# A change to a kernel

A Trainium2 kernel in Tile. Each change is traced through the code before it is run; then its result is given, and at the end why.

## The inputs

From the reference program:

~~~python
D_MODEL = 1024
BATCH = 1
SEQ = 256
DEPTH = 2
DEC_BATCH = 8
DEC_SEQ = 4
PAST_LEN = 1024
PAGE_SIZE = 128
N_BRANCH = 4
BRANCH_W = D_MODEL // 4
NORM_EPS = 1e-6
A_BLOCKS = 4
A_BLOCK_W = BRANCH_W // A_BLOCKS
A_CONV_W = 4
A_C = 8.0
B_HEAD = 64
B_HEADS = BRANCH_W // B_HEAD
B_DECAY_LORA = 64
B_AAA_LORA = 64
B_GATE_LORA = 128
B_GN_EPS = 64e-5
B_SPLITS = (BRANCH_W, BRANCH_W, BRANCH_W, B_DECAY_LORA, B_AAA_LORA, B_GATE_LORA)
B_COLS = BRANCH_W * 3 + B_DECAY_LORA + B_AAA_LORA + B_GATE_LORA
C_HEADS = 4
C_EXPAND = 128
C_VDIM = BRANCH_W // C_HEADS
C_FDIM = C_HEADS * C_EXPAND
C_CHUNK = 64
D_HEADS = 4
D_HEAD = BRANCH_W // D_HEADS
D_PATTERNS = ((128, 1), (512, 4), (2048, 16))
D_WIN_MAX = 2048
D_QBLOCK = 128
ROPE_THETA = 10000.0
NEG_INF = -1e30
D_FF = 3 * D_MODEL
FFN_CONV_W = 3
N_IN = 2 * BRANCH_W + B_COLS + 2 * C_FDIM + 5 * BRANCH_W + N_BRANCH * D_MODEL
kernel_name = 'hybrid_rglru_rwkv7_hgrn2_dilated_step'
~~~

The reference program's inputs, by name, type and shape:

~~~text
x_prompt: float32 [1, 256, 1024]
x_sample: float32 [8, 4, 1024]
state_a_h: float32 [2, 8, 256]
state_a_conv: float32 [2, 8, 3, 256]
state_b_wkv: float32 [2, 8, 4, 64, 64]
state_b_shift: float32 [2, 8, 1024]
state_c_s: float32 [2, 8, 4, 128, 64]
cache_d_k: float32 [2, 8, 1024, 4, 64]
cache_d_v: float32 [2, 8, 1024, 4, 64]
state_ffn_conv: float32 [2, 8, 2, 3072]
norm1_g: float32 [2, 1024]
w_in: float32 [2, 1024, 7936]
a_conv_w: float32 [2, 4, 256]
a_conv_b: float32 [2, 256]
a_gx_w: float32 [2, 4, 64, 64]
a_gx_b: float32 [2, 256]
a_ga_w: float32 [2, 4, 64, 64]
a_ga_b: float32 [2, 256]
a_lambda: float32 [2, 256]
b_mu: float32 [2, 1024]
b_w0: float32 [2, 256]
b_w2: float32 [2, 64, 256]
b_a0: float32 [2, 256]
b_a2: float32 [2, 64, 256]
b_g2: float32 [2, 128, 256]
b_k_k: float32 [2, 256]
b_k_a: float32 [2, 256]
b_r_k: float32 [2, 4, 64]
b_ln_w: float32 [2, 256]
b_ln_b: float32 [2, 256]
c_lb: float32 [2, 512]
c_norm_g: float32 [2, 64]
w_branch: float32 [2, 4, 256, 1024]
w_out: float32 [2, 1024, 1024]
norm2_g: float32 [2, 1024]
ffn_w_gate: float32 [2, 1024, 3072]
ffn_w_up: float32 [2, 1024, 3072]
ffn_conv_w: float32 [2, 3, 3072]
ffn_conv_b: float32 [2, 3072]
ffn_w_down: float32 [2, 3072, 1024]
final_norm_g: float32 [1024]
~~~

## The kernel

This version passes the check below. Parts that the changes do not touch are left out, as marked.

~~~python
from contextlib import ExitStack
import numpy as np
import concourse.bass as bass
import concourse.tile as tile
from concourse import mybir
from concourse._compat import with_exitstack
F32 = mybir.dt.float32
F32R = mybir.dt.float32r
U8 = mybir.dt.uint8
AF = mybir.ActivationFunctionType
ALU = mybir.AluOpType
AX = mybir.AxisListType
PSUM = bass.MemoryType.PSUM
ADD, SUB, MUL, MAX = ALU.add, ALU.subtract, ALU.mult, ALU.max
P = 128
DM = 1024
KT = DM // P
TP = 256
NB = 8
TS = 4
NS = NB * TS
N = TP + NS
L = 2
NF = 24
EPS = 1e-6
GN_EPS = 64e-5
WDEC = float(np.exp(-0.5)) * 0.5
TINY = 2.0 ** -60
NEG = -1e30
PARAMS = [
# ... lines 31 to 34 left out
POFF, NPV = {}, 0
# ... lines 36 to 38 left out
CONSTS = [
# ... lines 40 to 43 left out
COFF, NCST = {}, 0
# ... lines 45 to 47 left out
MASKS = [("u1", 64), ("u2", 64), ("u4", 64), ("u8", 64), ("u16", 64), ("u32", 64),
         ("b1", 32), ("l2", 32), ("l4", 32), ("l8", 32), ("l16", 32), ("s1d", 32), ("us", 128), ("ui", 128),
         ("sus", 32), ("sui", 32), ("s1", 32), ("s2", 32), ("sdg", 32)]
MOFF, NMSK = {}, 0
# ... lines 52 to 54 left out
def _constants():
    c = np.zeros((P, NCST), np.float32)
    more = {}
    def put(name, v):
        c[:, COFF[name]:COFF[name] + v.shape[1]] = v
# ... lines 60 to 62 left out
    put("id4", np.tile(np.eye(32), (4, 1)))
# ... lines 64 to 67 left out
    put("rst", np.tile(r, (P, 1)))
    def bias(d):
        n = (d <= 128).astype(int) + ((d % 4 == 0) & (d <= 512)) + ((d % 16 == 0) & (d <= 2048))
        n = np.where(d >= 0, n, 0)
        return np.where(n > 0, np.log(np.maximum(n, 1)), NEG)
# ... lines 73 to 82 left out
    more["rope"] = np.tile(np.stack([np.cos(ang), np.sin(ang)], axis=1), (4, 1, 1))
    put("vexp", (np.arange(NB)[None] == ((i % NS) // TS)[:, None]).astype(np.float32))
    m = np.zeros((P, NMSK), np.float32)
    def putm(name, v):
        m[:, MOFF[name]:MOFF[name] + v.shape[1]] = v
    s, t = i[:, None] % 64, np.arange(64)[None]
    for w in (1, 2, 4, 8, 16, 32):
        def half(a, b):
            return (a // (2 * w) == b // (2 * w)) & (a % (2 * w) < w) & (b % (2 * w) >= w)
# ... lines 92 to 100 left out
    same = s // TS == t // TS
# ... lines 102 to 108 left out
def dkeys():
    p = np.arange(512)
    return np.concatenate([p[p % 16 < 4], np.arange(512, 1024)])
TAGS = {"w": (4096, 3), "h": (4096, 3), "l": (4096, 3), "th": (1152, 8), "tp": (1152, 24), "y": (1152, 5), "yb": (1152, 4),
        "tmp": (1152, 4), "rs": (1152, 1), "a": (1280, 10), "b": (1152, 20), "kb": (2048, 10), "c2": (2688, 10), "kc": (2048, 7),
        "sm": (512, 8)}
BANKS = {"pm": 3, "xb": 2, "xc": 3}
GAP = {"B": 2, "S": 0, "C": 1, "D": 1, "E": 3}
STEPS = 4
PROJ = {"A": (2, 3, 0, 1),
# ... lines 119 to 121 left out
ORDER = "pA pB pC g0 g2 pD g1 g3"
@with_exitstack
def trunk(ctx, tc, I, O):
    nc = tc.nc
    V, G, S = nc.vector, nc.gpsimd, nc.scalar
    cp = ctx.enter_context(tc.tile_pool(name="cp", bufs=1))
    sb = ctx.enter_context(tc.tile_pool(name="sb", bufs=1))
    ps = ctx.enter_context(tc.tile_pool(name="ps", bufs=1, space=PSUM))
    uid = [0]
    def nm(s):
        uid[0] += 1
        return f"{s}{uid[0]}"
    def R(shape, tag, dt=F32):
        size, bufs = TAGS[tag]
        assert int(np.prod(shape[1:])) * 4 <= size, (shape, tag)
        return sb.tile(shape, dt, name=nm(tag), tag=tag, bufs=bufs)
    def T(tag, w=N, dt=F32):
        return R([P, w], tag, dt)
    def X(tag):
        return ps.tile([P, 512], F32, name=nm(tag), tag=tag, bufs=BANKS[tag])
    def fl(t):
        return t.rearrange("p a b -> p (a b)")
    def mm(o, a, b, start=True, stop=True):
        return nc.tensor.matmul(o, a, b, start=start, stop=stop)
    def tr(o, i):
        nc.tensor.transpose(o, i, ident)
    def act(o, i, f, **kw):
        S.activation(o, i, f, **kw)
    def lnexp():
        load = tc.keep_in_program_order(S.preload_act_table_set("natural_log_exp_and_others"))
        return tc.issue_after(load.ins)
    def tt(e, o, a, b, op):
        e.tensor_tensor(o, a, b, op)
    def stt(o, a, s, b, op0, op1):
        V.scalar_tensor_tensor(o, a, s, b, op0, op1)
    def ts(o, a, s1, op0, s2=None, op1=None, e=None):
        if op1 is None:
            (e or V).tensor_scalar(o, a, s1, None, op0)
        else:
            (e or V).tensor_scalar(o, a, s1, s2, op0, op1)
    def bc(ap, axis, shape):
        return ap.unsqueeze(axis).to_broadcast(shape)
    x = cp.tile([P, KT, N], F32, name="x")
    pv = cp.tile([P, L, NPV], F32, name="pv")
    cst = cp.tile([P, NCST], F32, name="cst")
    msk = cp.tile([P, NMSK], U8, name="msk")
# ... lines 168 to 170 left out
    for dst, src, k in ((x, I["xT"], 0), (early, I["w1"][0, 2], 0), (x, I["xT"], 2), (x, I["xT"], 4),
                        (early, I["w1"][0, 2], 4), (x, I["xT"], 6)):
        k = slice(k, k + (2 if dst is x else 4))
        nc.sync.dma_start(dst[:, k], src[:, k])
    ones = cp.tile([P, P], F32, name="ones")
    V.memset(ones, 1.0)
    rones = cp.tile([P, P], F32R, name="rones")
    V.tensor_copy(rones, ones)
    few = cp.tile([P, 4], F32, name="few")
# ... lines 180 to 182 left out
    def load_constants():
        nc.gpsimd.dma_start(cst, I["cst"])
        t = R([P, 2, P], "c2")
        nc.gpsimd.dma_start(t, I["blk"])
        act(blk, t, AF.Copy)
        for a in range(0, NMSK, 640):
            b = min(a + 640, NMSK)
            t = T("c2", b - a)
            nc.gpsimd.dma_start(t, I["msk"][:, a:b])
            G.tensor_copy(msk[:, a:b], t)
    def C(name, a=0, b=None):
        w = dict(CONSTS)[name]
        return cst[:, COFF[name] + a:COFF[name] + (w if b is None else b)]
    def M(name):
        return msk[:, MOFF[name]:MOFF[name] + dict(MASKS)[name]]
    def Mn(name, n):
        return bc(M(name), 1, [P, n, dict(MASKS)[name]])
    ident = C("ident")
    blk = cp.tile([P, 2, P], F32R, name="blk")
    bones, cent = blk[:, 0], blk[:, 1]
    qb = cp.tile([P, 2, 8, 32], F32, name="qb")
    qn = cp.tile([P, 2, P], F32, name="qn")
    zs = cp.tile([P, 5, NS], F32, name="zs")
    for t in (qb, qn, zs):
        G.memset(t, 0.0)
    der = cp.tile([P, L, 32], F32, name="der")
    DOFF = {n: 2 * i for i, n in enumerate(["hgx", "hga", "sn", "sp", "hw0", "ha0", "ka5", "ka1"])}
    DOFF.update(lb=16, om=20, no=24)
    def pcol(l, name, j=0):
        o = POFF[name] + j
        return pv[:, l, o:o + 1]
    def dcol(l, name, j=0):
        o = DOFF[name] + j
        return der[:, l, o:o + 1]
    def pgrp(name, n):
        return pv[:, :, POFF[name]:POFF[name] + n]
    def dgrp(name, n):
        return der[:, :, DOFF[name]:DOFF[name] + n]
    def derive():
# ... lines 222 to 224 left out
        lam = cp.tile([P, 8, L, 2], F32, name="lam")
# ... lines 226 to 241 left out
        lbt = cp.tile([P, 5, 4], F32, name="lbt")
# ... lines 243 to 258 left out
    def chunk(src, raw=None):
        n = (raw if src is None else src).shape[1]
        if raw is None:
            raw = R([P, n, P], "w")
            nc.sync.dma_start(raw, src)
        hi, lo = R([P, n, P], "h", F32R), R([P, n, P], "l", F32R)
        act(hi, raw, AF.Copy)
        tt(V, lo, raw, hi, SUB)
        return hi, lo
    def prod(o, w, k0, acts, start=True, stop=True):
        hi, lo = w
        n = len(acts)
        for i, (ah, al) in enumerate(acts):
            k = k0 + i
            mm(o, hi[:, k], ah, start=start and i == 0, stop=False)
            mm(o, hi[:, k], al, start=False, stop=False)
            mm(o, lo[:, k], ah, start=False, stop=stop and i == n - 1)
    turn = [0]
    def PM(free=False):
        turn[0] += 1
        return X("xc" if free and turn[0] % 2 else "pm")[:, :N]
    def split(tags, src, scale=None, eng=None):
        h, lo = tags() if callable(tags) else (T(tags, dt=F32R), T(tags, dt=F32R))
        if scale is None:
            act(h, src, AF.Copy)
            tt(eng or V, lo, src, h, SUB)
        else:
            act(h, src, AF.Copy, scale=scale)
            stt(lo, src, scale, h, MUL, SUB)
        return h, lo
    def exact(o, m, src, tag, eng=None):
        h, lo = split(tag, src, eng=eng)
        mm(o, m, h, stop=False)
        mm(o, m, lo, start=False)
    def square_sum(last=False):
        p = X("xc")[:, :N]
        acc = None
        table = lnexp()
        for k in range(KT):
            q = T("tmp")
            if k < KT - 1:
                tt(G, q, x[:, k], x[:, k], MUL)
            else:
                act(q, x[:, k], AF.Square)
            if acc is not None and (k < KT - 1 or not last):
                tt(G, q, q, acc, ADD)
            acc = q
            if last and k >= KT - 2:
                mm(p, ones, q, start=k == KT - 2, stop=k == KT - 1)
        if not last:
            exact(p, rones, acc, "tmp")
        r = T("rs")
        with table:
            act(r, p, AF.Ln, scale=1.0 / DM, bias=eps)
            act(r, r, AF.Exp, scale=-0.5)
        return r
    def norm(gname, l):
        return scaled(gname, l), square_sum()
    def scaled(gname, l):
        return [split("tp", x[:, k], scale=pcol(l, gname, k)) for k in range(KT)]
    def side_by_side(srcs, acts, first):
        ws = [chunk(s) for s in srcs]
        outs = [PM(True) for _ in srcs]
        for k, part in ((0, acts[:first]), (first, acts[first:])):
            for o, w in zip(outs, ws):
                prod(o, w, k, part, start=k == 0, stop=k > 0)
        return outs
    def first_norm():
        pin = tc.keep_in_program_order
        tp = [[T("tp", dt=F32R) for _ in range(2)] for _ in range(KT)]
        w = [R([P, KT, P], t, F32R) for t in "hl"]
        p = X("xc")[:, :N]
        def parts(k):
            c = pcol(0, "n1", k)
            pin(S.activation(tp[k][0], x[:, k], AF.Copy, scale=c))
            pin(V.scalar_tensor_tensor(tp[k][1], x[:, k], c, tp[k][0], MUL, SUB))
        def weights(h):
            pin(S.activation(w[0][:, h], early[:, h], AF.Copy))
            pin(V.tensor_tensor(w[1][:, h], early[:, h], w[0][:, h], SUB))
        def squares(k):
            q, q2 = T("tmp"), T("tmp")
            pin(S.activation(q, x[:, k], AF.Square))
            pin(V.tensor_tensor(q2, x[:, k + 1], x[:, k + 1], MUL))
            late = pin(V.tensor_tensor(q, q, q2, ADD))
            mm(p, ones, q, start=k == 0, stop=k == KT - 2)
            return late
        squares(0)
        parts(0)
        parts(1)
        weights(slice(0, 4))
        parts(2)
        parts(3)
        squares(2)
        weights(slice(4, 8))
        parts(4)
        parts(5)
        squares(4)
        parts(6)
        parts(7)
        late = squares(6)
        r = T("rs")
        pin(S.activation(r, p, AF.Ln, scale=1.0 / DM, bias=eps))
        late2 = pin(S.activation(r, r, AF.Exp, scale=-0.5))
        return [tuple(t) for t in tp], r, w, (late.ins, late2.ins)
    def sv(ap):
        return ap[:, TP:N].rearrange("p (b t) -> p b t", t=TS)
    def need(cols, j):
        while j not in cols:
            yield "wait"
        return cols.pop(j)
    def rows(h):
        return slice(64 * (h % 2), 64 * (h % 2) + 64)
    def hr(h):
        return slice(NS * h, NS * h + NS)
    def branch_a(l, cols, rs, ys):
        st = R([P, 2, NB, 4], "sm")
        G.dma_start(st, I["sa"][l])
        gw = R([P, 4, P], "kc")
        G.dma_start(gw, I["agw"][l])
        ho = R([P, 2, 1 + NB], "sm")
        co = R([P, 2, 1 + NB, 3], "sm")
        w = 312
        ge, ex = [], []
        for i in range(2):
            p = yield from need(cols, 2 + i)
            g = T("a")
            tt(V, g, p, rs, MUL)
            act(g, g, AF.Gelu_apprx_tanh)
            ge.append(g)
        for i in range(2):
            p = yield from need(cols, i)
            e = T("a", 315)
            es = e[:, 259:315].rearrange("p (b t) -> p b t", t=7)
            tt(V, e[:, 3:259], p[:, :TP], rs[:, :TP], MUL)
            tt(V, es[:, :, 3:7], sv(p), sv(rs), MUL)
            G.memset(e[:, 0:3], 0.0)
            G.tensor_copy(es[:, :, 0:3], st[:, i, :, 1:4])
            G.tensor_copy(co[:, i, 0], e[:, 256:259])
            G.tensor_copy(co[:, i, 1:], es[:, :, 4:7])
            ex.append(e)
        y, st2 = [], []
        for i in range(2):
            e = ex[i]
            xc = T("a", w)
            ts(xc, e[:, 0:w], pcol(l, "acw", i), MUL, pcol(l, "acb", i), ADD)
            for j in range(1, 4):
                stt(xc, e[:, j:j + w], pcol(l, "acw", 2 * j + i), xc, MUL, ADD)
            pg, pa = X("xc")[:, :w], X("xc")[:, :w]
            mm(pg, gw[:, i], xc)
            mm(pa, gw[:, 2 + i], xc)
            yield
            gx, ga = T("a", w), T("a", w)
            act(gx, pg, AF.Tanh, scale=0.5, bias=dcol(l, "hgx", i))
            act(ga, pa, AF.Tanh, scale=0.5, bias=dcol(l, "hga", i))
            a, tn = e[:, 0:w], T("a", w)
            act(tn, ga, AF.Tanh, scale=dcol(l, "sp", i), bias=dcol(l, "sp", i))
            act(a, ga, AF.Exp, scale=dcol(l, "sn", i), bias=dcol(l, "sn", i))
            stt(gx, gx, 1.0, xc, ADD, MUL)
            tt(G, ga, a, a, MUL)
            stt(tn, ga, 1.0, tn, ADD, MUL)
            ts(ga, tn, TINY, MAX)
            st2.append((xc, gx, ga, a, tn))
        for xc, gx, ga, a, tn in st2:
            act(ga, ga, AF.Ln)
        for xc, gx, ga, a, tn in st2:
            act(ga, ga, AF.Exp, scale=-0.5)
        for i, (xc, gx, ga, a, tn) in enumerate(st2):
            tt(G, tn, tn, ga, MUL)
            stt(gx, gx, 0.5, tn, MUL, MUL)
            a7 = a[:, 256:312].rearrange("p (b t) -> p b t", t=7)
            b7 = gx[:, 256:312].rearrange("p (b t) -> p b t", t=7)
            G.memset(a7[:, :, 2:3], 0.0)
            G.tensor_copy(b7[:, :, 2:3], st[:, i, :, 0:1])
            h = xc
            V.tensor_tensor_scan(h, a, gx, 0.0, MUL, ADD)
            h7 = h[:, 256:312].rearrange("p (b t) -> p b t", t=7)
            G.tensor_copy(ho[:, i, 0:1], h[:, 255:256])
            G.tensor_copy(ho[:, i, 1:].unsqueeze(2), h7[:, :, 6:7])
            yy = ge[i]
            tt(G, yy[:, :TP], h[:, :TP], yy[:, :TP], MUL)
            tt(G, sv(yy), h7[:, :, 3:7], sv(yy), MUL)
        nc.sync.dma_start(O["a_h"][l], ho)
        nc.sync.dma_start(O["a_conv"][l], co)
        for _ in range(12):
            yield
        for i in range(2):
            y.append(split("y", ge[i], eng=G))
            yield
        ys[0] = y
    def branch_b(l, cols, rs, ys_, spawn):
        sh = R([P, 8, NB], "sm")
        G.dma_start(sh, I["bsh"][l])
        lora = R([P, 2, 256], "kb")
        G.dma_start(lora, I["lora"][l])
        so = R([P, 8, 1 + NB], "sm")
        cm = {}
        for j in (6, 7, 2, 0, 4, 3, 1, 5):
            p = yield from need(cols, 10 + j)
            t, d = T("b"), T("b")
            tt(V, t, p, rs, MUL)
            t4 = sv(t)
            tt(G, d[:, 1:N], t[:, 0:N - 1], t[:, 1:N], SUB)
            ts(d[:, 0:1], t[:, 0:1], -1.0, MUL, e=G)
            tt(G, sv(d)[:, :, 0], sh[:, j], t4[:, :, 0], SUB)
            G.tensor_copy(so[:, j, 0:1], t[:, TP - 1:TP])
            G.tensor_copy(so[:, j, 1:], t4[:, :, TS - 1])
            stt(t, d, pcol(l, "mu", j), t, MUL, ADD)
            cm[j] = t
            if j == 6:
                act(t[0:64], t[0:64], AF.Tanh)
            elif j == 7:
                act(t, t, AF.Tanh, scale=0.5)
                ts(t, t, 0.5, MUL, 0.5, ADD)
        nc.sync.dma_start(O["b_shift"][l], so)
        r, k, v, wa, gl = [cm[0], cm[1]], [cm[2], cm[3]], [cm[4], cm[5]], cm[6], cm[7]
        at, rt, bt, kt, bv, elast = [], [], [], [], [], []
        lm = T("sm", 8)
        fac = T("sm", 8)
        els = R([P, 2, NB], "sm")
        pre = []
        for i in range(2):
            f = slice(i * P, (i + 1) * P)
            pw, pa = X("xb")[:, :N], X("xb")[:, :N]
            first = mm(pw, lora[0:64, 0, f], wa[0:64])
            with tc.issue_after(first.ins):
                mm(pa, lora[64:128, 0, f], wa[64:128])
            kk = T("b")
            act(kk, k[i], AF.Square, scale=pcol(l, "kk", i))
            yield
            lw, ta = T("b"), T("b")
            act(lw, pw, AF.Tanh, scale=0.5, bias=dcol(l, "hw0", i))
            act(ta, pa, AF.Tanh, scale=0.5, bias=dcol(l, "ha0", i))
            ts(lw, lw, -WDEC, MUL, -WDEC, ADD)
            lc = T("b")
            V.tensor_tensor_scan(lc, C("rst"), lw, 0.0, MUL, ADD)
            tt(G, lw, lc, lw, SUB)
            pre.append([lw, ta, lc, kk])
        for i in range(2):
            pn = X("xb")[:, :N]
            exact(pn, bones, pre[i][3], "b")
            yield
            ts(pre[i][3], pn, 1e-24, MAX, float(2 ** 20), MUL)
        for q in pre:
            act(q[3], q[3], AF.Ln)
        for q in pre:
            act(q[3], q[3], AF.Exp, scale=-0.5, bias=ln2x10)
        for i in range(2):
            lw, ta, lc, kk = pre[i]
            k2 = T("b")
            stt(kk, k[i], pcol(l, "kk", i), kk, MUL, MUL)
            ts(k2, ta, dcol(l, "ka5", i), MUL, dcol(l, "ka1", i), ADD)
            tt(G, k2, k2, k[i], MUL)
            b = T("b")
            stt(b, ta, 1.0, kk, ADD, MUL)
            ep, em = T("b"), T("b")
            for c in range(3):
                s = slice(c * P, c * P + P) if c < 2 else slice(TP, N)
                kn, kp = {}, {}
                if c < 2:
                    mid = lc[:, c * P + 63:c * P + 64]
                    n_ = lm[:, 2 * i + c:2 * i + c + 1]
                    ts(n_, mid, -1.0, MUL)
                    kn, kp = {"bias": n_}, {"bias": mid}
                act(ep[:, s], lc[:, s], AF.Exp, **kn)
                act(em[:, s], lc[:, s], AF.Exp, scale=-1.0, **kp)
                act(lw[:, s], lw[:, s], AF.Exp, **kn)
            tt(G, fac[:, 4 + i:5 + i], lc[:, 191:192], lc[:, 127:128], ADD)
            act(fac[:, 2 * i:2 * i + 1], fac[:, 4 + i:5 + i], AF.Exp, bias=lm[:, 2 * i:2 * i + 1])
            act(fac[:, 2 * i + 1:2 * i + 2], lc[:, 255:256], AF.Exp, bias=lm[:, 2 * i + 1:2 * i + 2])
            G.tensor_copy(els[:, i], sv(ep)[:, :, TS - 1])
            tt(V, ep, r[i], ep, MUL)
            stt(lw, kk, -1.0, lw, MUL, MUL)
            stt(b, b, 0.5, em, MUL, MUL)
            tt(G, em, k2, em, MUL)
            at.append(lw)
            rt.append(ep)
            bt.append(b)
            kt.append(em)
            rk = r[i]
            stt(rk, rk, pcol(l, "rk", i), k2, MUL, MUL)
            pb = X("xb")[:, :N]
            exact(pb, bones, rk, "b")
            yield
            tt(V, rk, pb, v[i], MUL)
            bv.append(rk)
        py = [T("b"), T("b")]
        done = []
        def samples():
            sc = slice(TP, N)
            p = X("xb")
            for n, (a, q) in enumerate(((bt, at), (kt, at), (bt, rt), (kt, rt))):
                for h in range(4):
                    mm(p[hr(h), n * NS:(n + 1) * NS], a[h // 2][rows(h), sc], q[h // 2][rows(h), sc])
            for h in range(4):
                mm(p[hr(h), P:P + 64], v[h // 2][rows(h), sc], ident[rows(h), rows(h)])
            yield
            abT, Y, Xi, t1 = (T("sm", NS) for _ in range(4))
            act(abT, p[:, :NS], AF.Copy)
            G.memset(Y, 0.0)
            V.copy_predicated(Y, M("sdg"), ones[:, :NS])
            V.copy_predicated(Y, M("s1"), abT)
            V.transpose(Xi, Y)
            for n, mk in enumerate(("sus", "sui", "sui")):
                V.copy_predicated(zs[:, n], M(mk), p[:, (n + 1) * NS:(n + 2) * NS])
            stk = T("b", 192)
            vh = stk[:, P:192]
            act(vh, p[:, P:192], AF.Copy)
            p = X("xb")
            for h in range(4):
                i, z = h // 2, 64 * (h % 2)
                one = ident[rows(h), rows(h)]
                mm(p[z:z + NS, i * 64:i * 64 + 64], bt[i][rows(h), sc], one)
                mm(p[z + NS:z + 64, i * 64:i * 64 + 64], kt[i][rows(h), sc], one)
            act(stk[:, :P], p[:, :P], AF.Copy)
            uv = R([P, 2, 64], "sm")
            for h in range(4):
                z = 64 * (h % 2) + NS
                G.tensor_copy(uv[z:z + NS, h // 2], vh[hr(h)])
            p = X("xb")
            for h in range(4):
                mm(p[hr(h), :NS], abT[hr(h)], Xi[hr(h)])
            yield
            act(t1, p[:, :NS], AF.Copy)
            p = X("xb")
            for h in range(4):
                mm(p[hr(h), :NS], t1[hr(h)], Y[hr(h)])
            yield
            V.copy_predicated(Y, M("s2"), p[:, :NS])
            s0 = [R([P, NB, 64], "kb") for _ in range(2)]
            for i in range(2):
                nc.sync.dma_start(s0[i], I["bs0"][l, :, i])
            sar = []
            for src in (at, rt):
                p = X("xb")
                for h in range(4):
                    mm(p[hr(h)], src[h // 2][rows(h), sc], s0[h // 2][rows(h)].rearrange("p b v -> p (b v)"))
                yield
                own, t = R([P, NB, 64], "kb"), T("sm", 64)
                tt(V, own, p.rearrange("p (b v) -> p b v", b=NB), bc(C("vexp"), 2, [P, NB, 64]), MUL)
                V.tensor_reduce(t, own.rearrange("p b v -> p v b"), AX.X, ADD)
                sar.append(t)
            p = X("xb")
            for h in range(4):
                mm(p[hr(h), :64], zs[hr(h), 0], vh[hr(h)])
            yield
            rr, u = T("sm", 64), T("sm", 64)
            tt(V, rr, p[:, :64], sar[0], ADD)
            p = X("xb")
            for h in range(4):
                mm(p[hr(h), :64], Y[hr(h)], rr[hr(h)])
            yield
            act(u, p[:, :64], AF.Copy)
            for h in range(4):
                z = 64 * (h % 2)
                G.tensor_copy(uv[z:z + NS, h // 2], u[hr(h)])
            for i in range(2):
                p = X("xb")
                for n, a in enumerate((vh, sar[1], u)):
                    for h in (2 * i, 2 * i + 1):
                        b = (zs[hr(h), 2], ident[hr(h), hr(h)], zs[hr(h), 1])[n]
                        mm(p[rows(h), :NS], a[hr(h)], b, start=n == 0, stop=n == 2)
                act(py[i][:, sc], p[:, :NS], AF.Copy)
            yield
            for i in range(2):
                ue = R([P, NB, 64], "kb")
                tt(G, ue, bc(uv[:, i], 1, [P, NB, 64]), bc(C("vexp"), 2, [P, NB, 64]), MUL)
                p = X("xb")
                for z in range(2):
                    mm(p[rows(z)], stk[rows(z), i * 64:i * 64 + 64], ue[rows(z)].rearrange("p b v -> p (b v)"))
                yield
                tt(V, s0[i], p.rearrange("p (b v) -> p b v", b=NB), s0[i], ADD)
                tt(G, s0[i], s0[i], bc(els[:, i], 2, [P, NB, 64]), MUL)
                nc.sync.dma_start(O["b_wkv_s"][l, :, i], s0[i])
            done.append(True)
        spawn(samples())
        def scores(a, q):
            ps_ = [X("xb"), X("xb")]
            for i in range(2):
                for c in range(2):
                    z, s = 2 * i + c, slice(c * P, c * P + P)
                    for h in range(2):
                        mm(ps_[h][:, z * P:(z + 1) * P], a[i][rows(h), s], q[i][rows(h), s])
            return [p.rearrange("p (a b) -> p a b", a=4) for p in ps_]
        ab, abo = (R([P, 8, 64], "kb") for _ in range(2))
        sab = scores(bt, at)
        yield
        for h, p in enumerate(sab):
            o = slice(4 * h, 4 * h + 4)
            for r in (0, 64):
                act(ab[r:r + 32, o], p[r:r + 32, :, r:r + 64], AF.Copy)
                act(ab[r + 32:r + 64, o, 0:32], p[r + 32:r + 64, :, r + 32:r + 64], AF.Copy)
            act(abo[0:64, o], p[0:64, :, 64:128], AF.Copy)
        Y4, X4 = (T("b", 256).rearrange("p (a b) -> p a b", a=8) for _ in range(2))
        G.tensor_copy(Y4, bc(C("id4"), 1, [P, 8, 32]))
        V.copy_predicated(Y4, Mn("b1", 8), ab[:, :, 0:32])
        V.transpose(fl(X4), fl(Y4))
        tk = [[None] * 3 for _ in range(2)]
        for pair in (((0, bt, 0), (0, kt, 1)), ((0, v, 2), (1, v, 2)), ((1, bt, 0), (1, kt, 1))):
            p = X("xb")
            for n, (i, src, _) in enumerate(pair):
                for c in range(2):
                    tr(p[:, (2 * n + c) * P:(2 * n + c + 1) * P], src[i][:, c * P:(c + 1) * P])
            yield
            for n, (i, _, m) in enumerate(pair):
                tk[i][m] = T("b", 256)
                act(tk[i][m], p[:, n * TP:(n + 1) * TP], AF.Copy)
        def blocks(a, b, half=(0, 1), to=None):
            p = X("xb")
            for z in range(8):
                for r in half:
                    mm(p[rows(r if to is None else to), z * 64:z * 64 + 64], a[rows(r), z], b[rows(r), z])
            return p.rearrange("p (a b) -> p a b", a=8)
        def quads(a, b, to=(0, 1, 2, 3), src=(0, 1, 2, 3)):
            p = X("xb")
            for z in range(8):
                for k, o in zip(src, to):
                    k, o = slice(32 * k, 32 * k + 32), slice(32 * o, 32 * o + 32)
                    mm(p[o, z * 32:z * 32 + 32], a[k, z], b[k, z])
            return p[:, :256].rearrange("p (a b) -> p a b", a=8)
        for m in (2, 4, 8, 16):
            p = quads(ab[:, :, 0:32], X4)
            yield
            t1 = R([P, 8, 32], "kb")
            act(t1, p, AF.Copy)
            p = quads(Y4, t1)
            yield
            V.copy_predicated(X4, Mn(f"l{m}", 8), p)
            V.transpose(fl(Y4), fl(X4))
        Y, Xi = R([P, 8, 64], "kb"), R([P, 8, 64], "kb")
        G.memset(Y, 0.0)
        G.memset(Xi[0:64], 0.0)
        p = quads(ab[:, :, 32:64], X4, (1, 3), (0, 2))
        yield
        t1 = R([P, 8, 32], "kb")
        for o in (slice(32, 64), slice(96, 128)):
            act(t1[o], p[o], AF.Copy)
        for k in range(4):
            o = slice(32 * k, 32 * k + 32)
            G.tensor_copy(Y[o, :, 32 * (k % 2):32 * (k % 2) + 32], Y4[o])
            if k < 2:
                G.tensor_copy(Xi[o, :, 32 * k:32 * k + 32], X4[o])
        p, p2 = quads(t1, Y4, (0, 2), (1, 3)), quads(Y4, t1, (1,), (1,))
        yield
        act(Y[0:32, :, 32:64], p[0:32], AF.Copy)
        V.tensor_copy(Y[64:96, :, 32:64], p[64:96])
        act(Xi[32:64, :, 0:32], p2[32:64], AF.Copy)
        p = blocks(abo, Xi, (0,), 1)
        yield
        t1, Z = R([P, 8, 64], "kb"), R([P, 8, 64], "kb")
        act(t1[64:128], p[64:128], AF.Copy)
        G.tensor_copy(Z[64:128], Y[64:128])
        p = blocks(t1, Y, (1,), 0)
        yield
        act(Z[0:64], p[0:64], AF.Copy)
        G.memset(Y[64:128], 0.0)
        zz = [[], []]
        for a, q, mk in ((kt, at, "us"), (bt, rt, "ui"), (kt, rt, "ui")):
            pair = scores(a, q)
            yield
            for h, p in enumerate(pair):
                z = R([P, 4, P], "kb")
                G.memset(z, 0.0)
                V.copy_predicated(z, Mn(mk, 4), p)
                zz[h].append(z)
        def hc(h):
            return slice(64 * h, 64 * h + 64)
        st = None
        for c in range(2):
            s = slice(c * P, c * P + P)
            p = X("xb")
            if c:
                for i in range(2):
                    mm(p[:, i * P:(i + 1) * P], at[i][:, s], st[:, i], start=i == 0, stop=False)
            for i in range(2):
                for h in range(2):
                    mm(p[:, i * P + 64 * h:i * P + 64 * h + 64], zz[h][0][:, 2 * i + c],
                       tk[i][2][:, c * P + 64 * h:c * P + 64 * h + 64], start=c == 0, stop=c == 0 or i + h == 2)
            yield
            rr = T("b", 256)
            act(rr, p[:, :256], AF.Copy)
            p = X("xb")
            for i in range(2):
                for h in range(2):
                    z, o = 4 * h + 2 * i + c, slice(i * P + 64 * h, i * P + 64 * h + 64)
                    mm(p[0:64, o], Y[:, z], rr[:, o])
                    mm(p[64:128, o], Z[:, z], rr[:, o])
            yield
            u = R([P, 2, P], "b")
            act(fl(u), p[:, :256], AF.Copy)
            p = X("xb")
            for i in range(2):
                for m in (1, 0):
                    for h in range(2):
                        o, tc_ = p[rows(h), i * 64:i * 64 + 64], slice(c * P + 64 * h, c * P + 64 * h + 64)
                        mm(o, tk[i][m][:, tc_], tk[i][2][:, tc_] if m else u[:, i, hc(h)], start=m == 1, stop=m == 0)
            yield
            if c == 0:
                nst = R([P, 2, P], "b")
                G.memset(nst, 0.0)
                for i in range(2):
                    for h in range(2):
                        act(nst[rows(h), i, hc(h)], p[rows(h), i * 64:i * 64 + 64], AF.Copy,
                            scale=fac[rows(h), 2 * i:2 * i + 1])
            else:
                nst = R([P, 2, 64], "sm")
                for h in range(2):
                    tt(V, nst[rows(h)], p[rows(h), :P].rearrange("p (i v) -> p i v", i=2), st[rows(h), :, hc(h)], ADD)
                for i in range(2):
                    ts(nst[:, i], nst[:, i], fac[:, 2 * i + 1:2 * i + 2], MUL)
                nc.sync.dma_start(O["b_wkv_p"][l], nst)
            p = X("xb")
            for i in range(2):
                if c:
                    mm(p[:, i * P:(i + 1) * P], st[:, i], rt[i][:, s], start=True, stop=False)
                for m in (2, 1):
                    for h in range(2):
                        o, tc_ = p[rows(h), i * P:(i + 1) * P], slice(c * P + 64 * h, c * P + 64 * h + 64)
                        mm(o, tk[i][2][:, tc_] if m == 2 else u[:, i, hc(h)], zz[h][m][:, 2 * i + c],
                           start=c == 0 and m == 2, stop=m == 1)
            yield
            for i in range(2):
                act(py[i][:, s], p[:, i * P:(i + 1) * P], AF.Copy)
            st = nst
        while not done:
            yield "wait"
        out, sqs = [], []
        for i in range(2):
            p = X("xb")[:, :N]
            exact(p, cent, py[i], "b")
            yield
            sq, yc = T("b"), py[i]
            act(sq, p, AF.Square)
            act(yc, p, AF.Copy)
            sqs.append(sq)
        for i in range(2):
            p = X("xb")[:, :N]
            exact(p, bones, sqs[i], "b")
            yield
            act(sqs[i], p, AF.Ln, scale=1.0 / 64, bias=gneps)
        for sq in sqs:
            act(sq, sq, AF.Exp, scale=-0.5)
        for i in range(2):
            sq, yc = sqs[i], py[i]
            stt(yc, yc, pcol(l, "lnw", i), sq, MUL, MUL)
            stt(yc, yc, pcol(l, "lnb", i), bv[i], ADD, ADD)
            p = X("xb")[:, :N]
            mm(p, lora[:, 1, i * P:(i + 1) * P], gl)
            yield
            tt(V, yc, yc, p, MUL)
            out.append(split("yb", yc, eng=G))
        ys_[1] = out
    def branch_c(l, i, cols, rs, ys):
        W2, PW = 2 * N, 2 * TP
        def pr(t, h):
            return t[:, h * TP:(h + 1) * TP]
        def sa(t, h):
            return t[:, PW + h * NS:PW + (h + 1) * NS]
        fq = []
        for js in (22, 18):
            t = T("c2", W2)
            for h in range(2):
                p = yield from need(cols, js + 2 * i + h)
                tt(V, pr(t, h), p[:, :TP], rs[:, :TP], MUL)
                tt(V, sa(t, h), p[:, TP:N], rs[:, TP:N], MUL)
            fq.append(t)
        vg = []
        for js in (26, 28):
            p = yield from need(cols, js + i)
            t = T("a")
            tt(V, t, p, rs, MUL)
            vg.append(t)
        (f, q), (v, cg) = fq, vg
        ts(f, f, -44.0, MAX)
        k, tot = T("c2", W2), T("c2", 552)
        ys.setdefault("c1", []).append(i)
        while len(ys["c1"]) < 2:
            yield "wait"
        act(f, f, AF.Exp, scale=-1.0)
        yield
        act(f, f, AF.Ln, bias=1.0)
        act(f, f, AF.Exp, scale=-1.0)
        yield
        g = f
        for h in range(2):
            n = 2 * i + h
            for part in (pr, sa):
                act(part(k, h), part(f, h), AF.Identity, scale=dcol(l, "no", n), bias=dcol(l, "om", n))
                ts(part(g, h), part(f, h), dcol(l, "om", n), MUL, dcol(l, "lb", n), ADD)
        yield
        att = R([P, 4, 64], "kc")
        G.memset(att, 0.0)
        zi = zs[0:64, 3 + i]
        def level_out(*levels):
            p = X("xc")
            for n, (sk, sq, _, smask) in enumerate(levels):
                for c in range(2):
                    for h in range(2):
                        z = 4 * n + 2 * c + h
                        for r in range(2):
                            cs = slice(h * TP + c * P + 64 * r, h * TP + c * P + 64 * r + 64)
                            mm(p[rows(r), z * 64:z * 64 + 64], sk[:, cs], sq[:, cs])
                if smask is not None:
                    mm(p[0:64, 256:320], sk[:, PW:], sq[:, PW:])
            yield
            for n, (_, _, mask, smask) in enumerate(levels):
                V.copy_predicated(att, Mn(mask, 4), p[:, n * 256:(n + 1) * 256].rearrange("p (a b) -> p a b", a=4))
                if smask is not None:
                    for h in range(2):
                        V.copy_predicated(zi[hr(h)], M(smask)[hr(h)], p[hr(h), 256 + NS * h:256 + NS * (h + 1)])
        def ev(t, w=W2):
            return t[:, :w].rearrange("p (x m) -> p x m", m=2)[:, :, 0]
        def od(t, w=W2):
            return t[:, :w].rearrange("p (x m) -> p x m", m=2)[:, :, 1]
        sk = T("c2", W2)
        act(ev(sk), ev(k), AF.Copy)
        V.reciprocal(od(sk), od(g))
        tt(V, od(sk), od(sk), od(k), MUL)
        tt(V, od(q), od(q), od(g), MUL)
        yield from level_out((sk, q, "u1", "s1d"))
        q2 = q.rearrange("p (x m) -> p x m", m=2)
        tt(V, q2, q2, bc(ev(g), 2, [P, N, 2]), MUL)
        tt(V, ev(k), ev(k), od(g), MUL)
        t_ = tot[:, 0:N]
        tt(G, t_, ev(g), od(g), MUL)
        o = N
        for m in (2, 4, 8, 16, 32):
            yield from level_out((k, q, f"u{m}", f"s{m}" if m == 2 else None))
            w = W2 if m == 2 else PW
            nb = w // (2 * m)
            first, second = ev(t_, 2 * nb), od(t_, 2 * nb)
            kb, qb_ = (t[:, :w].rearrange("p (x m) -> p x m", m=2 * m) for t in (k, q))
            tt(V, kb[:, :, :m], kb[:, :, :m], bc(second, 2, [P, nb, m]), MUL)
            tt(V, qb_[:, :, m:], qb_[:, :, m:], bc(first, 2, [P, nb, m]), MUL)
            t_ = tot[:, o:o + nb]
            tt(G, t_, first, second, MUL)
            if m == 2:
                tsam = t_[:, 128:144]
            o += nb
        kh, qh = k, q
        el = T("sm", 32)
        G.tensor_copy(el[:, 0:8], t_)
        G.tensor_copy(el[:, 8:24], tsam)
        elr = el[:, 0:8].rearrange("p (h c) -> p h c", c=4)
        els = el[:, 8:24].rearrange("p (h b) -> p h b", h=2)
        def c64(t):
            return t[:, :PW].rearrange("p (h c m) -> p h c m", c=4, m=64)
        p = X("xc")
        for c in range(2):
            for h in range(2):
                z = 2 * c + h
                mm(p[0:64, z * 64:z * 64 + 64], c64(kh)[:, h, 2 * c], c64(qh)[:, h, 2 * c + 1])
        yield
        ato = R([P, 4, P], "kc")
        G.memset(ato[64:128, :, 0:64], 0.0)
        G.tensor_copy(ato[0:64, :, 0:64], att[0:64])
        G.tensor_copy(ato[64:128, :, 64:P], att[64:128])
        act(ato[0:64, :, 64:P], p[0:64, :256].rearrange("p (z m) -> p z m", z=4), AF.Copy)
        for t, c, z in ((kh, 0, 1), (qh, 3, 2)):
            tt(G, c64(t)[:, :, c], c64(t)[:, :, c], elr[:, :, z:z + 1].to_broadcast([P, 2, 64]), MUL)
        p = X("xc")
        for h in range(2):
            mm(p[:, h * P:(h + 1) * P], kh[:, h * TP:h * TP + P], qh[:, h * TP + P:(h + 1) * TP])
        yield
        a01 = R([P, 2, P], "kc")
        act(fl(a01), p[:, :256], AF.Copy)
        tt(G, el[:, 24:26], elr[:, :, 2], elr[:, :, 3], MUL)
        tt(G, c64(kh)[:, :, 2], c64(kh)[:, :, 2], elr[:, :, 3:4].to_broadcast([P, 2, 64]), MUL)
        for c in range(2):
            tt(G, c64(kh)[:, :, c], c64(kh)[:, :, c], bc(el[:, 24:26], 2, [P, 2, 64]), MUL)
        p = X("xc")
        for c in range(3):
            o = min(c * P, N - P)
            tr(p[:, c * P:(c + 1) * P], v[:, o:o + P])
        yield
        vt = T("a", 320)
        act(vt[:, :256], p[:, :256], AF.Copy)
        for h in range(2):
            act(vt[hr(h), 256:], p[96:128, 256 + 64 * h:320 + 64 * h], AF.Copy)
        vts = vt[0:64, 256:320]
        p = X("xc")
        for c in range(2):
            for h in range(2):
                z = 2 * c + h
                tr(p[:, z * P:(z + 1) * P], kh[:, h * TP + c * P:h * TP + (c + 1) * P])
        yield
        kt = R([P, 4, P], "kc")
        act(fl(kt), p, AF.Copy)
        p = X("xc")
        for h in range(2):
            for c in range(2):
                mm(p[:, h * 64:(h + 1) * 64], kt[:, 2 * c + h], vt[:, c * P + h * 64:c * P + (h + 1) * 64],
                   start=c == 0, stop=c == 1)
        yield
        stp = T("sm", P)
        act(stp, p[:, :P], AF.Copy)
        nc.sync.dma_start(O["c_s_p"][l, :, 2 * i:2 * i + 2].rearrange("p h v -> p (h v)"), stp)
        p = X("xc")
        for o_, c, m, start, stop in ((0, 0, ato, True, True), (P, 0, a01, True, False), (P, 1, ato, False, True)):
            for h in range(2):
                mm(p[rows(h), o_:o_ + P], vt[:, c * P + h * 64:c * P + (h + 1) * 64], m[:, 2 * c + h], start=start, stop=stop)
        yield
        o = T("a")
        act(o[:, :TP], p[:, :TP], AF.Copy)
        s0 = []
        for h in range(2):
            t = R([P, NB, 64], "kc")
            nc.sync.dma_start(t, I["cs0"][l, :, 2 * i + h])
            s0.append(t)
        p = X("xc")
        for h in range(2):
            mm(p[rows(h)], qh[:, PW:], s0[h].rearrange("p b v -> p (b v)"))
        yield
# ... lines 971 to 994 left out
        for h in range(2):
# ... lines 996 to 1001 left out
            tt(V, s0[h], s0[h], p.rearrange("p (b v) -> p b v", b=NB), ADD)
            nc.sync.dma_start(O["c_s_s"][l, :, 2 * i + h], s0[h])
        sq = T("a")
        act(sq, o, AF.Square)
# ... lines 1006 to 1017 left out
    def branch_d(l, cols, rs, ys, spawn):
# ... lines 1019 to 1042 left out
        for src in rot:
            t = R([P, 2, TP], "kc")
            for i in range(2):
                for z in range(2):
                    nc.sync.dma_start(t[64 * z:64 * z + 32, i], src[0][64 * i + 32 * z:64 * i + 32 * z + 32, :TP])
                    nc.sync.dma_start(t[64 * z + 32:64 * z + 64, i], src[1][64 * i + 32 * z:64 * i + 32 * z + 32, :TP])
            stk.append(t)
        qs, ks_ = stk
# ... lines 1051 to 1056 left out
        for i in range(2):
            nc.sync.dma_start(O["d_k"][l, i], k[i])
            nc.sync.dma_start(O["d_v"][l, i], v[i])
        for j in range(2):
            for h in range(4):
# ... lines 1062 to 1068 left out
        def load_k(n):
            for g in range(4):
                kcs.append(T("c2", 640))
                nc.sync.dma_start(kcs[-1], I["kc"][l, 2 * g + n // 2, :, n % 2])
        def load_v(n):
            for g in range(4):
                vcs.append(R([P, 5, P], "c2"))
                nc.sync.dma_start(vcs[-1], I["vc"][l, 2 * g + n // 2, :, n % 2])
        load_k(0)
        load_k(1)
# ... lines 1079 to 1097 left out
            def quarter(g):
                return slice(32 * g, 32 * g + 32)
# ... lines 1100 to 1163 left out
        def scores(i):
            ps_ = [X("xc")[:, :384] for _ in range(2)]
            for lo, q0, w in ((0, 0, P), (P, P, TP)):
                for z, p in enumerate(ps_):
                    mm(p[:, lo:lo + w], qs[rows(z), i, q0:q0 + P], ks_[rows(z), i, :w])
            return ps_
        def softmax(p):
            e = R([P, 3, P], "kc")
            den, nmx = T("sm", 2), T("sm", 2)
            stt(fl(e), p, 0.125, fl(dbp), MUL, ADD)
            parts = ((0, e[:, 0]), (1, fl(e[:, 1:])))
            for n, er in parts:
                V.tensor_reduce(nmx[:, n:n + 1], er, AX.X, MAX, negate=True)
                act(er, er, AF.Exp, bias=nmx[:, n:n + 1], accum_out=den[:, n:n + 1])
            V.reciprocal(den, den)
            for n, er in parts:
                ts(er, er, den[:, n:n + 1], MUL)
            return e
# ... lines 1182 to 1212 left out
    for l in range(L):
# ... lines 1214 to 1224 left out
        slot = [0]
# ... lines 1226 to 1241 left out
        def unit(o, w, k0, acts, step=3):
            n = len(acts)
            for a in range(0, n, step):
                prod(o, w, k0 + a, acts[a:a + step], start=a == 0, stop=a + step >= n)
                mix()
# ... lines 1247 to 1254 left out
        def ahead():
            if srcs:
                ready.append(chunk(srcs.pop(0)))
        def weights():
            if not ready:
                ahead()
            w = ready.pop(0)
            ahead()
            return w
        def proj(j):
# ... lines 1265 to 1274 left out
            if (l, j) == (0, 2):
                with tc.issue_after(late[0]), tc.issue_after(late[1]):
                    derive()
        def gates(n):
# ... lines 1279 to 1343 left out
        def hparts():
            n = len(hm)
            if n < 10:
                return T("b", dt=F32R), T("b", dt=F32R)
            if n < 19:
                t = R([P, 2, N], "c2", F32R)
                return t[:, 0], t[:, 1]
            return T("kb", dt=F32R), T("kb", dt=F32R)
        for j in range(NF):
            if begun:
# ... lines 1354 to 1379 left out
            hm.append(split(hparts, h, eng=G))
        nc.sync.dma_start(O["f_conv"][l], fo)
        for m in range(KT):
            o = PM(True)
# ... lines 1384 to 1391 left out
    for k in range(KT):
        if k < KT - 1:
            tt(G if k in (1, 3, 5) else V, fin[k], fin[k], rs, MUL)
        else:
            stt(fin[k], x[:, k], pcol(0, "nf", k), rs, MUL, MUL)
        (nc.sync if k % 2 == 0 else nc.scalar).dma_start(O["yT"][:, k], fin[k])
OUTS = {
    "yT": (P, KT, N), "a_h": (L, P, 2, 1 + NB), "a_conv": (L, P, 2, 1 + NB, 3),
# ... lines 1400 to 1403 left out
def pack(inp):
# ... lines 1405 to 1408 left out
    def kpc(w, cols):
        return w.reshape(L, w.shape[1] // P, P, cols // P, P).transpose(0, 3, 2, 1, 4)
# ... lines 1411 to 1423 left out
    def fm(v):
        return v.reshape(L, -1, P).transpose(2, 0, 1)
    parts = {
# ... lines 1427 to 1430 left out
        "cng": fm(np.tile(a["c_norm_g"], (1, 4))), "fcw": fm(a["ffn_conv_w"]), "fcb": fm(a["ffn_conv_b"]),
# ... lines 1432 to 1442 left out
    f["agw"] = gw
    f["lora"] = np.stack([np.concatenate([a["b_w2"], a["b_a2"]], axis=1), a["b_g2"]], axis=2)
    f["bsh"] = a["state_b_shift"].reshape(L, NB, 8, P).transpose(0, 3, 2, 1)
    f["bs0"] = a["state_b_wkv"].reshape(L, NB, 2, 2, 64, 64).transpose(0, 3, 5, 2, 1, 4).reshape(L, P, 2, NB, 64)
# ... lines 1447 to 1472 left out
def kernel(**inputs):
# ... lines 1474 to 1476 left out
    arrays, I, O = {}, {}, {}
    for name, v in pack(inputs).items():
        arrays[f"in_{name}"] = v
        I[name] = nc.dram_tensor(f"in_{name}", v.shape, mybir.dt.from_np(v.dtype), kind="ExternalInput").ap()
    for name, shape in OUTS.items():
        O[name] = nc.dram_tensor(f"out_{name}", shape, F32, kind="ExternalOutput").ap()
    with tile.TileContext(nc, schedule_with_timeline_sim=True) as tc:
        trunk(tc, I, O)
    r = _run(nc, [arrays], core_ids=[0])
    return unpack({name: np.asarray(r.results[0][f"out_{name}"]) for name in OUTS})
~~~

## The check

Each version is built for the chip and then run in the instruction-level simulator with its race detector on. The run must end, and the outputs must be finite and agree with the reference within bounds. A version can fail by a data race, a semaphore race, a deadlock, NaN or inf, wrong values, a read of memory that it has not written, or a refusal by the build. The simulator fills memory that was never written with NaN and refuses most reads of bytes that still belong to an earlier tile. Tile gives a tile its slot at its first write; tiles of one tag take their slots in the order in which the code first writes them, while other ready work may be reordered; a deadlock over slots is found when the kernel is built. The race detector takes semaphore waits and drains, with what follows from them, as order. Queue order serves between TensorE's matmuls and transposes, except in the row-tile case below; on another engine it does not order a compute instruction's write after an earlier compute instruction's read, whatever the distance. It also counts as data races, when nothing orders them, two engines on one PSUM bank and 32-partition quadrant, reads included; two matmuls from different row tiles of one tiling mode into one bank and quadrant; and two Pool instructions in which different Q7 cores both read or both write the same 16 partitions, the cores being counted from each operand's start partition. A wait on an engine's compute instruction covers its earlier compute instructions. Most reads of SBUF or PSUM bytes last written under another tensor's name are refused, padding included.

## Change 1, to the kernel above

~~~diff
--- before.py
+++ after.py
@@ -448,8 +448,11 @@
     def branch_b(l, cols, rs, ys_, spawn):
         sh = R([P, 8, NB], "sm")
         G.dma_start(sh, I["bsh"][l])
-        lora = R([P, 2, 256], "kb")
-        G.dma_start(lora, I["lora"][l])
+        lora, lz = T("b", 256), R([P, 2, 256], "kb")
+        for n in range(2):
+            G.memset(lz[64 * (1 - n):64 * (2 - n), n], 0.0)
+            G.dma_start(lz[64 * n:64 * (n + 1), n], I["lora"][l, 64 * n:64 * (n + 1), 0])
+        G.dma_start(lora, I["lora"][l, :, 1])
         so = R([P, 8, 1 + NB], "sm")
         cm = {}
         for j in (6, 7, 2, 0, 4, 3, 1, 5):
@@ -479,9 +482,8 @@
         for i in range(2):
             f = slice(i * P, (i + 1) * P)
             pw, pa = X("xb")[:, :N], X("xb")[:, :N]
-            first = mm(pw, lora[0:64, 0, f], wa[0:64])
-            with tc.issue_after(first.ins):
-                mm(pa, lora[64:128, 0, f], wa[64:128])
+            mm(pw, lz[:, 0, f], wa)
+            mm(pa, lz[:, 1, f], wa)
             kk = T("b")
             act(kk, k[i], AF.Square, scale=pcol(l, "kk", i))
             yield
@@ -802,7 +804,7 @@
             stt(yc, yc, pcol(l, "lnw", i), sq, MUL, MUL)
             stt(yc, yc, pcol(l, "lnb", i), bv[i], ADD, ADD)
             p = X("xb")[:, :N]
-            mm(p, lora[:, 1, i * P:(i + 1) * P], gl)
+            mm(p, lora[:, i * P:(i + 1) * P], gl)
             yield
             tt(V, yc, yc, p, MUL)
             out.append(split("yb", yc, eng=G))
~~~

### Trace

1. The diff, hunk by hunk.
 - Hunk 1: `lora` changes from a `kb` tile [P,2,256] to a `b` tile [P,256]. A new `kb` tile `lz` [P,2,256] gets two `G.memset`s and two half loads, and `lora` gets one load of index 1.
 - Hunk 2: the two K=64 matmuls with `issue_after` become two K=128 matmuls on `lz[:, n, f]` and all of `wa`, into `pw` and `pa` (`xb`).
 - Hunk 3: the gate matmul reads `lora[:, i*P:(i+1)*P]`.

2. Shapes and sources. `f["lora"]` is a stack on axis 2 of (concatenated `b_w2`,`b_a2`) and `b_g2`, so [L,128,2,256]. `I["lora"][l, 0:64, 0]` is [64,256] and matches `lz[0:64, 0]`. `I["lora"][l, :, 1]` is [128,256] and matches `lora`. `lz` takes 2*256*4 = 2048 bytes, the `kb` limit. `lora` takes 1024 of 1152 in `b`. The assert in `R` holds for both.

3. Is every byte of `lz` written before the matmul?
 - n=0: memset of `lz[64:128, 0]`, load of `lz[0:64, 0]`.
 - n=1: memset of `lz[0:64, 1]`, load of `lz[64:128, 1]`.
 - The four pieces are disjoint and cover [128,2,256]. The matmuls depend on all of them through Tile. Starts 0 and 64 are legal on Pool, as is an SBUF target.

4. Pool cores. The two memsets start at partitions 64 and 0 and write 64 partitions each, so no two cores write the same 16 partitions. In layer 1 the `kb` slot may have held an `hparts` tile, whose low part was written by `G` from partition 0. The Trainium skill's GPSIMD page states that consecutive Pool instructions do not synchronise the cores. Here, however, that tile was read by TensorE matmuls, which waited for Pool, and the slot is given out only after those reads. The order goes through a semaphore, so this closes.

5. Values of the new matmuls. `pw` = lz[:,0].T @ wa: rows 0-63 hold `b_w2` times tanh'd `wa[0:64]`, and rows 64-127 are 0 times `wa[64:128]`. `pa` is the mirror. Could 0 times something be NaN? `wa` is `cm[6]`: `tt(V, t, p, rs, MUL)` writes all 128 partitions and N columns, `stt(t, d, ...)` likewise, and `d` is covered by columns 1..N-1, column 0 and the sample starts. All are finite, so the zero half adds exactly 0.

6. Removed `issue_after`. It kept the row tile at 64 behind the one at 0. Both matmuls now use all rows, so they are not two row tiles of one mode. `pw` and `pa` are separate `xb` tiles, hence separate banks, each with start and stop by default. N=288 columns is 1152 bytes, under a 2 KiB bank. No order is lost that anything needs.

7. Gate matmul. `lora[:, 0:128]` and `[:, 128:256]` are `b_g2`, loaded in full under that name. It is the same operand as the former index 1. Only the slot's unused tail stays unwritten, and nothing reads it.

8. `kb` slots (10). Formerly `lora` held one for all of the branch. `lz` is released after the second `pa`, so demand there falls from `scores` on.

9. `b` slots (20): `lora` now holds one from the start to the last gate matmul. Does a peak overflow?
 - Mixing loop: lora 1 + eight `t` + `d`s, which die at once.
 - Pre-loop: 1 + 8 + (lw, ta, lc, kk) * 2 = 17. The `exact` pair then comes after `wa` dies: 16 + 2 = 18.
 - Third loop, i=0: lora 1, r 2, k 2, v 2, gl 1, pre 8 = 16. With k2, b, ep, em this is 20, even before k[0] and ta[0] die. It fits.
 - i=1 starts from lora, r 2, k[1], v 2, gl = 7, four finished and pre[1] four = 15; plus four is 19.

10. The peak after that. Fixed: lora 1, bv 2, gl 1, at/rt/bt/kt 8 = 12. To these come v 2 (dying after pair 2), `stk` 1 (in `samples`), `py` 2 (slot at the first write, late in `samples`), Y4 and X4, and six `tk`. If `samples` is done before pair 3, then 12 + 2 + 2 + 6 = 22, over 20 by two (21 without `lora`). Is this a deadlock?
 - `tk[1][0]` and `tk[1][1]` must wait for two releases. The candidates are X4 and Y4.
 - X4 is last read by `quads(ab[:, :, 32:64], X4, ...)` and the copies into Xi. Y4 is last read by `quads(t1, Y4, ...)`, `quads(Y4, t1, ...)` and the copies into Y. None of these needs `tk` or a new `b` tile: their `t1`, `Y`, `Xi` are `kb`.
 - Pair 3 holds one `xb` bank meanwhile, leaving one. The m-loop uses one bank at a time. `p, p2` are written in turn: `p` is read by ACT and by `V.tensor_copy` and is free for `p2`. Nothing needs two banks at once before `scores` for `zz`.
 - X4's release gives `tk[1][0]` its slot, Y4's release gives `tk[1][1]`: 12 + 2 + 6 = 20. The fit is exact.

11. Does the interleave of `samples` spoil step 10? A bad order would have a `py` PSUM tile take the second bank between pair 3 and `p2`, its copy queued behind `tk[1][1]`. `GAP` gives S 0 and B 2, and `py` comes after seven yields of `samples`, while pair 3's copies come after four of B's. That suggests `py` is written first, but `mix` is left out, so it is not guessed further.

 If `stk` and `py` are both live early, tk[0][1] sees 12+2+1+2+2+2 = 21. Pair 2's transposes on the second bank still free v. This closes on the same reordering.

12. After the peak. `zz` frees bt and kt: 16 live, then rr, u, nst reach 19. In c=1, st, rr, u give 19. The closing `exact` calls run with far fewer, as `tk`, at and rt are gone.

13. Layers. `hparts` takes 20 `b` tiles in the feed-forward part, after the branches of that layer, when `lora` is released. Layer 1's `lora` waits for a hidden-part tile to be consumed, by matmuls that do not depend on it. This closes on the printed lines; whether branch D uses `b` stands in left-out lines.

14. Weighing. Values, coverage, engine rules and bank use are clean. The riskiest new access is the long-lived `b` slot of `lora`. It is closed by the release of X4 and Y4 before the `zz` scores, with exactly 20 slots in use, on the assumption that other ready work passes the waiting copies. The forecast is a pass, with a slot deadlock found at build as the main alternative.

Verdict before the run: it passes the check (chance of passing: 66 in 100).

### Result

The version deadlocked.

~~~text
DeadlockException: Deadlock detected!
Tile xb233_1298 (needed by I-1299, InstMatmult from kernel.py::145) is waiting for a slot of tag 'xb' of pool 'ps' (bufs=2); all of that tag's slots are held by xb224_1242, xb230_1286.
Tile b184_1041 (needed by I-1293, InstActivation from kernel.py::149) is waiting for a slot of tag 'b' of pool 'sb' (bufs=20); all of that tag's slots are held by b101_608, b119_728, b133_802, b145_847, b162_923, b163_925, b164_926, b173_986, b174_988, b175_989, b183_1040, b194_1104, b198_1136, b199_1137, b209_1189, b210_1191, b222_1238, b223_1240, b39_183, b89_526.
Tile c2623_3687 (needed by I-3688, InstDMACopy from kernel.py::1074) is waiting for a slot of tag 'c2' of pool 'sb' (bufs=10); all of that tag's slots are held by c2429_2676, c2573_3490, c2574_3492, c2575_3494, c2576_3496, c2577_3498, c2578_3500, c2579_3502, c2580_3504, c2622_3685.
Tile h700_4136 (needed by I-4138, InstActivation from kernel.py::149) is waiting for a slot of tag 'h' of pool 'sb' (bufs=3); all of that tag's slots are held by h671_3927, h676_3964, h684_4037.
Tile w716_4271 (needed by I-4272, InstDMACopy from kernel.py::263) is waiting for a slot of tag 'w' of pool 'sb' (bufs=3); all of that tag's slots are held by w699_4134, w704_4188, w711_4229.
If the tiles on a line above must be live at the same time, raise bufs= for their tag or give some of them another tag.
  line 1485, in kernel: with tile.TileContext(nc, schedule_with_timeline_sim=True) as tc:
~~~

## Trying a fix

Twenty `b` slots are held: `lora` (b39_183), gl, bv 2, at/rt/bt/kt 8, py[0] (b183_1040), `stk`, Y4, X4 and four `tk`. I-1293, the sample copy into py[1] (b184_1041), needs a 21st, so its bank xb230_1286 stays held. Bank xb224_1242 belongs to the third transpose pair, whose copies into new `b` tiles come behind py[1] in tag order. The next `xb` tile, xb233_1298, finds no bank, so the quads that would end X4 and Y4 cannot run. The `T("b", 256)` for `lora` set this off: without it the count is exactly 20. A repair has to take this long-lived tile out of `b`. Tag `kb` held the old `lora` equally long, so returning there adds nothing once `lz` is released.

~~~diff
--- before.py
+++ after.py
@@ -449,5 +449,5 @@
         sh = R([P, 8, NB], "sm")
         G.dma_start(sh, I["bsh"][l])
-        lora, lz = T("b", 256), R([P, 2, 256], "kb")
+        lora, lz = T("kb", 256), R([P, 2, 256], "kb")
         for n in range(2):
             G.memset(lz[64 * (1 - n):64 * (2 - n), n], 0.0)
~~~

py[1] becomes the twentieth `b` tile, its copy frees xb230_1286, and the quads can run, as before the change. The new load is one more `kb` slot until the second `pa` matmul, before the branch's other `kb` tiles are written. In layer 1 both wait for hidden-part tiles that earlier matmuls consume. The 1024 bytes fit. Left-out lines using `kb` are the remaining risk, a small one beside the restored `b` count. Chance of passing: 88 in 100.

The patched version passed the check.

The run confirms that `lora` back in `kb` leaves a slot for `py[1]` and that the extra early `kb` tile fits; the patched version was not run on a chip. The patch cures the fault and keeps the zero-padded matmuls, giving up only the move to `b`. The sentence "A repair has to take this long-lived tile out of `b`" is too strict: the message also offers a higher `bufs=` for the tag or another tag for some other of the tiles, and neither was tried. That I-1299 is a quads matmul, and how `mix` interleaves the generators, were inferred past left-out lines and are not proven by the pass.

## Why change 1 failed

The deciding rule is the check's statement of Tile: tiles of one tag are first written in the order in which the code writes them, so the quads' `xb` tile cannot take a bank ahead of pair 3's tile and the second `py` PSUM tile. Both of those wait for `b` slots, and the message shows that none was free. Before the change `lora` lay in `kb`, `py[1]` took the last `b` slot, and its copy emptied its PSUM bank for the work that releases more slots.

On a chip. The build stops while the instructions are being ordered, so no program exists and nothing reaches a chip.

The trace in hindsight. Step 11 asked the right question: a `py` PSUM tile in the second bank while pair 3 holds the first. It then closed on "That suggests `py` is written first", without counting slots at that moment. The suggestion itself held: `py[1]` stood ahead of `tk[1][0]` in tag order. The step looked for harm only in a copy queued behind `tk[1][1]`, but the copy at the head of the line had no slot either. The step's last count, 21 at `tk[0][1]`, frees the two `v` tiles but does not add pair 2's own two `tk` tiles, which bring it back to 21, so "This closes on the same reordering" is false. Reordering could not help, because both `xb` banks were held by tiles whose copies lacked a `b` slot.

Step 10 counted only with `samples` done, so it dropped `stk`. The printed code keeps `stk` alive: `mm(p[rows(z)], stk[rows(z), i * 64:i * 64 + 64], ...)` comes after the `py` copies. Counting at the second `py` copy, with pairs 1 and 2 evacuated, gives all 20 slots taken before `py[1]`. The claim "Nothing needs two banks at once" covers the main body of `branch_b` alone, yet `spawn(samples())` draws on the same two banks.

Step 14's "exactly 20 slots in use" therefore rests on one favourable interleaving. The value, coverage and row-tile steps met no contradiction in the runs, and the patched version passed with those lines unchanged.

To carry over. When a long-lived tile moves to a tag that two interleaved generators share, count that tag's holders at each copy out of a shared PSUM tag, and check whether a waiting copy holds the bank that the slot's release needs.
